# A change to a kernel

A Trainium2 kernel in raw Bass. Each change is traced through the code before it is run; then its result is given, and at the end why.

## The inputs

From the reference program:

~~~python
D_MODEL = 1024
BATCH = 1
SEQ = 512
DEPTH = 2
N_MIXERS = 2
N_REC_LAYERS = (DEPTH + 1) // 2
N_ATT_LAYERS = DEPTH // 2
EPS = 1e-6
D_RNN = D_MODEL
RG_BLOCKS = 4
RG_BW = D_RNN // RG_BLOCKS
CONV_W = 4
RG_C = 8.0
H_ATT = 16
D_QK = 64
D_V = 64
D_LAT = 128
H_IDX = 8
D_IDX = 64
TOPK_MAX = 256
Q_BLOCK = 128
ATT_SCALE = D_QK ** -0.5
IDX_W_SCALE = (H_IDX ** -0.5) * (D_IDX ** -0.5)
ATT_IN_SPLITS = [H_ATT * D_QK,
                 H_ATT * D_QK + D_LAT,
                 H_ATT * D_QK + D_LAT + H_IDX * D_IDX,
                 H_ATT * D_QK + D_LAT + H_IDX * D_IDX + D_IDX]
ATT_IN_DIM = ATT_IN_SPLITS[-1] + H_IDX
NUM_BUCKETS = 32
MAX_DISTANCE = 128
MAX_EXACT = NUM_BUCKETS // 2
D_FF = 4 * D_MODEL
DEPTH_2 = 1
GLA_HEADS = 4
GLA_KEY_DIM = D_MODEL // 2
GLA_VALUE_DIM = D_MODEL
GLA_HEAD_K = GLA_KEY_DIM // GLA_HEADS
GLA_HEAD_V = GLA_VALUE_DIM // GLA_HEADS
GATE_RANK = 16
GATE_NORMALIZER = 16.0
CHUNK = 64
POOL_GROUPS = 4
POOL_WIDTH = D_MODEL // 2
def setup_inputs(seed=0):
    out = dict(first_inputs(seed))
    for name, value in second_inputs(seed + 1).items():
        if name != "x":
            out[name + "_2"] = value
    return out
def setup_inputs(seed=0):
    import zlib
    import numpy as np
    out = dict(_drawn_inputs(seed))
    spreads = {}
    factors = {'rec_b_a': 8.0,
     'rec_b_x': 8.0,
     'att_kv_norm_g': 8.0,
     'rel_bias': 2.812,
     'b_decay_fwd_2': 4.916,
     'b_decay_bwd_2': 4.915,
     'gla_norm_2': 3.555,
     'pool_scale_2': 2.723,
     'norm_ffn_2': 2.672}
    for name, (base, spread) in spreads.items():
        noise = np.random.default_rng([zlib.crc32(name.encode()), seed]).standard_normal(out[name].shape)
        drawn = base * np.exp(spread * noise) if base else spread * noise
        out[name] = __import__('jax').numpy.asarray(drawn.astype(out[name].dtype))
    for name, factor in factors.items():
        out[name] = (out[name] * factor).astype(out[name].dtype)
    return out
~~~

## The kernel

This version passes the check below. Parts that the changes do not touch are left out, as marked.

~~~python
import concourse.bass as bass
from concourse import mybir
from contextlib import ExitStack
import numpy as np
F = mybir.dt.float32
R = mybir.dt.float32r
BF = mybir.dt.bfloat16
U32 = mybir.dt.uint32
ALU = mybir.AluOpType
ACT = mybir.ActivationFunctionType
KB = 1024
S = 512
FG = [(0, 8), (8, 8), (16, 6)]
class Ring:
# ... lines 15 to 23 left out
    def bank(self, label):
        return self.banks[self.place(label)[0]]
# ... lines 26 to 34 left out
    def put(self, label):
        return self.filled[self.place(label)[0]], 1
    def take(self, label):
        return self.emptied[self.place(label)[0]], 1
class Steps:
    def __init__(self, sem):
        self.sem, self.n = sem, 0
# ... lines 42 to 57 left out
def program(nc, I, out, scratch):
    ctx = ExitStack()
    def sem(name):
        return ctx.enter_context(nc.semaphore(name))
    base = (nc.sbuf_base + 255) // 256 * 256
    count = [0]
    def at(name, offset, shape, dt=F):
# ... lines 65 to 68 left out
        return nc.alloc_sbuf_tensor_at(f"{name}_{count[0]}", shape, dt, offset=base + offset)
# ... lines 70 to 74 left out
    Ahi = at("Ahi", o_ahi, [128, 8, S], R)
    Alo = at("Alo", o_alo, [128, 8, S], R)
    stage = [at("stage", o_stage + i * 8 * KB, [128, 8, 256]) for i in range(2)]
    whi = [at("whi", o_whi + i * 8 * KB, [128, 8, 256], R) for i in range(2)]
    wlo = [at("wlo", o_wlo + i * 8 * KB, [128, 8, 256], R) for i in range(2)]
    ro2_hi, ro2_lo = at("ro2_hi", o_ahi + 8 * KB, [128, 8, 256], R), at("ro2_lo", o_alo + 8 * KB, [128, 8, 256], R)
# ... lines 81 to 90 left out
    def pool(name, kb, shape, dt=F):
        return at(name, o_pool + kb * KB, shape, dt)
    def f32(ap):
        return ap.bitcast(F)
# ... lines 95 to 113 left out
    ring = Ring(banks[:6], [sem(f"s_full{i}") for i in range(6)], [sem(f"s_free{i}") for i in range(6)])
# ... lines 115 to 182 left out
    for label, n0 in ((("Q", 0), Q0), (("K", 0), K0), (("V", 0), V0), (("V", 1), V0 + 256), (("Q", 1), Q0 + 256), (("R", 0), R0),
                      (("K", 1), K0 + 256), (("R", 1), R0 + 256), (("GA", 0), GA0), (("V", 2), V0 + 512), (("R", 2), R0 + 512),
                      (("GA", 1), GA0 + 256), (("V", 3), V0 + 768), (("R", 3), R0 + 768), (("GA", 2), GA0 + 512), (("GA", 3), GA0 + 768)):
# ... lines 186 to 236 left out
    for m in range(8):
# ... lines 238 to 241 left out
        if m == 3:
            ring.add(("uk", 0), ("uk", 1))
    ring.add(*[("K", c) for c in range(8)])
    for t in range(34):
        if t < 32:
            ring.add(("s", 2 * t), ("s", 2 * t + 1))
        if t < 8:
            ring.add(("val", t // 2, t % 2))
# ... lines 250 to 258 left out
    pair(("K", 0), ("qk", 1), ("qk", 3))
# ... lines 260 to 262 left out
    for h in range(4):
# ... lines 264 to 266 left out
        else:
            ring.add(("on", h - 1, 0), ("on", h - 1, 1))
            pair(("R", h), ("r", 2 * h), ("r", 2 * h + 1))
        between = ("R", 0) if h == 0 else ("GA", h - 1)
# ... lines 271 to 276 left out
        if h == 0:
            pair(("K", 1), ("qk", 5), ("qk", 7))
# ... lines 279 to 303 left out
    blocks(("fd", 2), 7)
    ring.add(*[("y", 0, j) for j in range(4)], ("fd", 2, 7), *[("y", 1, j) for j in range(4)], "rt2")
    u_end["fd", 2, 3] = ("fd", 2, 7)
    ends = [u_end[label] for label, u in sorted(u_of.items(), key=lambda x: x[1])]
    s_v0, s_v1, s_v2, s_xin = sem("s_v0"), sem("s_v1"), sem("s_v2"), [sem(f"s_xin{b}") for b in range(4)]
    s_const = sem("s_const")
    CONST = {name: i + 1 for i, name in enumerate(["ident0", "identb0", "ones", "onesc", "eps", "ident", "identb",
                                                   "maskf0", "maskb0", "maskf1", "masks", "maskb1", "maskb2"])}
    s_ahi, s_alo = sem("s_ahi"), sem("s_alo")
    FILL = {"rec": 0, "mlp0": 8, "att": 16, "mlp1": 24, "gla": 32, "ffn": 40}
    s_sq = sem("s_sq")
    SQ = {"mlp0": 0, "att": 8, "mlp1": 16, "ffn": 24, "out": 32}
    s_rstd = sem("s_rstd")
    RSTD = {"mlp0": 1, "att": 2, "mlp1": 3, "gla": 4, "ffn": 5}
    s_dve, s_act = sem("s_dve_steps"), sem("s_act_steps")
    s_ssq, s_ssd, s_diag, s_vec = sem("s_ssq"), sem("s_ssd"), sem("s_diag"), sem("s_vec")
    s_xc, s_xch, s_xcl, s_spl, s_spl2 = sem("s_xc"), sem("s_xch"), sem("s_xcl"), sem("s_spl"), sem("s_spl2")
    s_v, s_dec, s_a2, s_w1, s_r, s_ux, s_scan = (sem(n) for n in ("s_v", "s_dec", "s_a2", "s_w1", "s_r", "s_ux", "s_scan"))
    s_gelu, s_tap = sem("s_gelu"), sem("s_tap")
    s_mix, s_yh, s_yl = sem("s_mix"), sem("s_yh"), sem("s_yl")
    s_q, s_hhi, s_hlo = sem("s_q"), sem("s_hhi"), sem("s_hlo")
    s_uk, s_uv, s_sc, s_oh, s_kk = (sem(n) for n in ("s_uk", "s_uv", "s_sc", "s_oh", "s_kk"))
    s_g = [sem(f"s_g{i}") for i in range(2)]
    s_kkd, s_csq, s_c = (sem(n) for n in ("s_kkd", "s_csq", "s_c"))
    s_pen, s_found = [sem(f"s_pen{j}") for j in range(4)], sem("s_found")
    s_sco = [sem(f"s_sco{j}") for j in range(4)]
# ... lines 330 to 335 stand in the diff
    s_abs, s_ln, s_cum, s_ex, s_ke, s_qe, s_xl, s_exl, s_kd = (sem(n) for n in (
        "s_abs", "s_ln", "s_cum", "s_ex", "s_ke", "s_qe", "s_xl", "s_exl", "s_kd"))
    s_st, s_o, s_osq, s_gno, s_gns, s_on, s_o2h, s_o2l = (sem(n) for n in ("s_st", "s_o", "s_osq", "s_gno", "s_gns", "s_on", "s_o2h", "s_o2l"))
    s_rth, s_sr, s_ta, s_m, s_uz, s_po = (sem(n) for n in ("s_rth", "s_sr", "s_ta", "s_m", "s_uz", "s_po"))
    s_m2, s_mg, s_mgh, s_mgl = (sem(n) for n in ("s_m2", "s_mg", "s_mgh", "s_mgl"))
    s_ft, s_fgate, s_fu = sem("s_ft"), sem("s_fgate"), sem("s_fu")
    s_y, s_rtok, s_sq7, s_yt = sem("s_y"), sem("s_rtok"), sem("s_sq7"), sem("s_yt")
    s_out = [sem(f"s_out{j}") for j in range(4)]
    xtok = pool("xtok", 0, [128, 4, 1024])
    xsq = pool("xsq", 16, [128, 1024])
    diag = pool("diag", 20, [128, 4, 128])
    ssq = pool("ssq", 22, [128, 8])
    xsd = pool("xsd", 24, [128, 1024])
    NT = 94
    sqt, sqa, std, rstd = (pool(n, NT + 2 * i, [128, S]) for i, n in enumerate(("sqt", "sqa", "std", "rstd")))
    gt = [pool("gt", 102 + 2 * i, [128, S]) for i in range(2)]
    XC = pool("XC", 0, [128, 8, S])
    XCh, XCl = pool("XCh", 16, [128, 8, S], R), pool("XCl", 32, [128, 8, S], R)
    G = pool("G", 48, [128, 8, S])
    pads = [pool("pads", 84 + 2.25 * i, [128, 3 + S]) for i in range(3)]
    TR = pool("TR", 64, [128, 8, S])
    U = pool("U", 32, [128, 8, S])
    YSh, YSl = pool("YSh", 16, [128, 8, S], R), pool("YSl", 32, [128, 8, S], R)
    tmp = [pool("tmp", 80 + 2 * i, [128, S]) for i in range(6)]
    Hhi = [pool("Hhi", 32 * i, [128, 8, S], R) for i in range(2)]
    Hlo = [pool("Hlo", 16 + 32 * i, [128, 8, S], R) for i in range(2)]
    ht = [pool("ht", 64 + 2 * i, [128, S]) for i in range(4)]
    hq = [pool("hq", 72 + 2 * i, [128, S]) for i in range(4)]
    KT, VT = at("KT", o_ahi, [128, 8, S]), at("VT", o_alo, [128, 4, 1024])
    OSh, OSl = pool("OSh", 0, [128, 8, S], R), pool("OSl", 16, [128, 8, S], R)
    qi = pool("qi", 32, [128, 4, S])
    kk = pool("kk", 40, [128, S])
    rel = [pool("rel", 42 + 2 * i, [128, S]) for i in range(4)] + [pool("rel", 18 + 2 * i, [128, S]) for i in range(4)]
    w_uk = pool("w_uk", 50, [128, 8, 128])
    GB = pool("GB", 32, [128, 16, S])
    QT = pool("QT", 64, [128, 8, S])
    pt = [pool("pt", kb, [128, S]) for kb in (80, 82, 94, 96)] + [at("pt", o_stage + (8 + 2 * i) * KB, [128, S]) for i in range(4)]
    pt0 = [pool("pt0", 2 * i + 1.5, [128, 128]) for i in range(8)]
# ... lines 374 to 380 stand in the diff
    wiT = pool("wiT", 91.5, [128, S])
    wit = pool("wit", 93.5, [128, 4, 8])
# ... lines 383 to 388 stand in the diff
    sqb, sqt2 = gt
    QK = pool("QK", 0, [128, 8, S])
    V = pool("V", 16, [128, 4, 4, 256])
    lr = pool("lr", 32, [96, S])
    CM = pool("CM", 34, [128, 8, 64])
    wdec = pool("wdec", 36, [96, 512])
    SR = pool("SR", 48, [128, 8, S])
    O2h, O2l = pool("O2h", 48, [128, 8, S], R), pool("O2l", 0, [128, 8, S], R)
    t1_, t2_, cum, qe, ke = ([pool(n, 64 + 12 * d + 2 * i, [128, S]) for d in range(2)] for i, n in enumerate(("t1", "t2", "cum", "qe", "ke")))
    sc_t = [pool("sc_t", 74 + 12 * d, [128, 4, 128]) for d in range(2)]
    kdt = [pool("kdt", 72 + 12 * d, [128, 4, 128]) for d in range(2)]
    ST = [pool("ST", 88, [128, 7, 256]), pool("ST", 40, [128, 7, 256])]
    On = pool("On", 96, [128, 4, 256])
    rth = [pool("rth", 102 + 2 * i, [128, S]) for i in range(2)]
    TA = pool("TA", 16, [128, 8, S])
    M = pool("M", 80, [128, 8, S])
    MGh, MGl = pool("MGh", 64, [128, 8, S], R), pool("MGl", 32, [128, 8, S], R)
    pooled = pool("pooled", 64, [128, 4, S])
    w_pool = pool("w_pool", 72, [128, 4, 256])
    invc = pool("invc", 76, [128, S])
    upad = [pool("upad", 32 + 2.25 * i, [128, 16 + S + 16]) for i in range(2)]
    us = [pool("us", 36.5 + 2.25 * i, [128, 16 + S + 16]) for i in range(2)]
    rr = [pool("rr", 41 + 2 * i, [128, S]) for i in range(2)]
    fg = [pool("fg", 64 + 2 * i, [128, S]) for i in range(4)]
    fu = [pool("fu", 72 + 2 * i, [128, S]) for i in range(4)]
    ft = [pool("ft", 80 + 2 * i, [128, S]) for i in range(4)]
# ... lines 415 to 443 left out
    def whole(u):
        return max(k.stop for k, _, _ in units[u]), max(n.stop for _, n, _ in units[u])
# ... lines 446 to 471 left out
    def gpsimd_program(e):
        def lo(u):
# ... lines 474 to 476 left out
            e.tensor_tensor(lo_of(u)[:, 0:nk, 0:n], stage[s][:, 0:nk, 0:n], f32(hi_of(u)[:, 0:nk, 0:n]), ALU.subtract).then_inc(s_lo[s], 1)
# ... lines 478 to 526 left out
        for m in range(8):
            square("att", m, ring.free(("dn", 0, 3, m)))
        e.wait_ge(*ring.full(("dn", 0, 3, 7)))
        e.dma_start(w_uk[:, :, :], I["att_w_uk"][0, :, :, :].rearrange("(c a) d l -> (a d) c l", a=2)).then_inc(s_uk, 16)
        e.dma_start(rb[:, :], I["rel_bias"]).then_inc(s_oh, 16)
        e.dma_start(oh[:, :], I["onehot"]).then_inc(s_oh, 16)
        e.wait_ge(s_kkd, 1)
        e.dma_start(kk[64:128, :], kk[0:64, :]).then_inc(s_kk, 16)
        e.wait_ge(*ring.free("c"))
        e.tensor_tensor(cvar[:, :], cT[:, :], cT[:, :], ALU.mult).then_inc(s_csq, 1)
        lo(49)
        e.wait_ge(*ring.free("root_a"))
        e.dma_start(w_uv[:, :, :], I["att_w_uv"][0, :, :, :].rearrange("h c v -> c h v")).then_inc(s_uv, 16)
        def causal(j, *ready):
            d = work[:, wk_off[j] + j * 128:wk_off[j] + (j + 1) * 128]
            e.wait_ge(*ready)
            e.affine_select(out=d, in_=d, compare_op=ALU.is_ge, fill=-3.0e38, base=0, pattern=[[-1, 128]], channel_multiplier=1).then_inc(s_sco[j], 1)
        def add_score(j, h):
            nk = (j + 1) * 128
            wsl = work[:, wk_off[j]:wk_off[j] + nk]
            e.wait_ge(s_relw, (3 if j == 3 else 11) + h)
            if h > 1:
                e.wait_ge(*scored((j, h - 1)))
            e.tensor_tensor(wsl, wsl, rel[h][:, 0:nk], ALU.add).then_inc(s_relp, 1)
        causal(1, *scored((1, 7)))
        e.wait_ge(*ring.free(("gv", 0)))
# ... lines 553 to 558 stand in the diff
            add_score(3, h)
        causal(3, *scored((3, 7)))
        lo(52)
        for h in range(1, 8):
            add_score(0, h)
        causal(0, *scored((0, 7)))
        def bias_load(h0, h1, i):
            src = bass.AP(scratch.tensor, 640 * h0, [[1, 128], [640, h1 - h0], [1, S]])
            e.dma_start(GB[:, h0:h1, :], src).then_inc(s_g[i], 16)
        e.wait_ge(*ring.full(("uk", 1)))
        e.wait_ge(*ring.full(("dot", 0, 7)))
        e.wait_ge(s_sc, 16)
        bias_load(0, 8, 0)
        bias_load(8, 16, 1)
        def penalty(j):
            wsl, psl = work[:, wk_off[j]:wk_off[j] + (j + 1) * 128], pen[:, wk_off[j]:wk_off[j] + (j + 1) * 128]
            if j:
                e.wait_ge(s_found, (j + 1) * 16 - 16)
                e.tensor_scalar(psl, wsl, -3.2e38, -1e30, ALU.is_gt, ALU.mult).then_inc(s_pen[j], 1)
            else:
                e.wait_ge(s_sco[0], 1)
                e.tensor_scalar(psl, wsl, -2.9e38, -1e30, ALU.is_lt, ALU.mult).then_inc(s_pen[j], 1)
        penalty(0)
        penalty(1)
        lo(53)
        lo(54)
# ... lines 585 to 645 left out
    def tensor_program(e):
# ... lines 647 to 655 left out
        def three(ps, hi, lo, rh, rl, first, last):
            e.matmul(ps, hi, rh, start=first, stop=False)
            e.matmul(ps, hi, rl, start=False, stop=False)
            return e.matmul(ps, lo, rh, start=False, stop=last)
        def product(label, s, c0_, hi, lo, nk=8, k0=0, ka=0, width=128, ready=None, n0=0):
            ps = begin(label)
            for k in range(nk):
                if ready is not None:
                    e.wait_ge(ready, n0 + ka + k + 1)
                i = three(ps[0:width, :], hi_of(s)[:, k0 + k, c0_:c0_ + width], lo_of(s)[:, k0 + k, c0_:c0_ + width],
                          hi[:, ka + k, :], lo[:, ka + k, :], k == 0, k == nk - 1)
            i.then_inc(*ring.put(label))
# ... lines 668 to 674 left out
        def transposes(label, parts, ident_=ident):
# ... lines 676 to 678 left out
            t.then_inc(*ring.put(label))
        def root(label, fill):
            ps = begin(label)
            e.wait_ge(s_sq, SQ[fill] + 8)
            e.matmul(ps[:, :], ones[:, :], sqa[:, :], start=True, stop=True).then_inc(*ring.put(label))
# ... lines 684 to 694 left out
        ps = begin("v0")
        e.transpose(ps[:, 0:16], rows0[:, :], ident[0:16, 0:16]).then_inc(*ring.put("v0"))
# ... lines 697 to 699 left out
        ps = begin("v1")
        e.wait_ge(s_v1, 16 * len(small1))
        e.transpose(ps[:, 0:nr1], rows1[0:nr1, :], ident[0:nr1, 0:nr1]).then_inc(*ring.put("v1"))
        def first_root():
# ... lines 704 to 707 left out
            t.then_inc(*ring.put("root_x"))
        def other_columns():
            ps = begin("v2")
            e.wait_ge(s_v2, 16 * len(small2))
            e.transpose(ps[:, 0:nr2], rows2[0:nr2, :], ident[0:nr2, 0:nr2]).then_inc(*ring.put("v2"))
        def first_product(m, half):
            cols = slice(256 * half, 256 * half + 256)
            ps = ring.bank(("xr", m)) if half else begin(("xr", m))
            for k in range(8):
                if m == 0:
                    e.wait_ge(s_alo if half else s_alo_a, k + 1)
                i = three(ps[:, cols], whi[0][:, k, m * 128:(m + 1) * 128], wlo[0][:, k, m * 128:(m + 1) * 128], Ahi[:, k, cols], Alo[:, k, cols], k == 0, k == 7)
            if half:
                i.then_inc(*ring.put(("xr", m)))
# ... lines 722 to 740 left out
        for half in range(2):
            for m in range(4):
# ... lines 743 to 746 left out
                for k in range(4 * half, 4 * half + 4):
                    if m == 0:
                        e.wait_ge(s_yl, k + 1)
                    i = three(ps[:, :], hi_of(s)[:, k, m % 2 * 128:m % 2 * 128 + 128], lo_of(s)[:, k, m % 2 * 128:m % 2 * 128 + 128],
                              YSh[:, k, :], YSl[:, k, :], k == 0, k == 7)
                if half:
                    i.then_inc(*ring.put(("ro", m)))
# ... lines 754 to 768 left out
        ps = begin("wit")
# ... lines 770 to 772 left out
        t.then_inc(*ring.put("wit"))
        ps = begin("cn")
        e.wait_ge(s_csq, 1)
        e.matmul(ps[:, :], ones[:, :], cvar[:, :], start=True, stop=True).then_inc(*ring.put("cn"))
        def dots_of(group):
            for label in group:
                _, j, h = label
                nk, p0 = (j + 1) * 128, (h % 2) * 64
                ps = begin(label)
                e.wait_ge(*ring.free(("qi", h // 2)))
                e.matmul(ps[:, 0:nk], qi[p0:p0 + 64, h // 2, j * 128:(j + 1) * 128], kk[p0:p0 + 64, 0:nk],
                         start=True, stop=True).then_inc(*ring.put(label))
        e.wait_ge(s_kk, 16)
        dots_of(dot_groups[0])
        s = take_unit(("qi", 1))
        product(("qi", 2), s, 0, Ahi, Alo)
        product(("qi", 3), s, 128, Ahi, Alo)
        dots_of(dot_groups[1])
        e.wait_ge(s_oh, 32)
        for i in range(2):
            ps = begin(("gv", i))
            e.matmul(ps[0:16, 0:320], rb[:, :], oh[:, i * 320:(i + 1) * 320], start=True, stop=True).then_inc(*ring.put(("gv", i)))
        for m in range(8):
            if m < 6:
                dots_of(dot_groups[m + 2])
            if m % 2 == 0:
                s = take_unit(("q", m // 2))
            product(("q", m), s, m % 2 * 128, Ahi, Alo)
            if m == 3:
# ... lines 802 to 819 stand in the diff
            if t % 8 == 0:
                e.wait_ge(s_pen[j], 1)
            for i in (2 * t, 2 * t + 1):
                h = tiles[i][1]
                p0 = (h % 2) * 64
                ps = begin(("s", i))
                if j == 0:
                    e.wait_ge(*ring.free(("K", h // 2)))
                    e.wait_ge(*ring.free(("q", h // 2)))
                e.matmul(ps[:, 0:nk], QT[p0:p0 + 64, h // 2, j * 128:(j + 1) * 128], KT[p0:p0 + 64, h // 2, 0:nk], start=True, stop=False)
            for i in (2 * t, 2 * t + 1):
                e.matmul(ring.bank(("s", i))[:, 0:nk], identb[:, :], pen[:, wk_off[j]:wk_off[j] + nk], start=False, stop=True).then_inc(*ring.put(("s", i)))
        def turn_p(i):
            j, h = tiles[i]
            e.wait_ge(s_p, i + 1)
            transposes(("t", i), [p_of(i)[:, k * 128:(k + 1) * 128] for k in range(j + 1)])
        def gather(t):
            j, h = tiles[2 * t]
            g, c = t // 4, t % 4
            if t % 4 == 0 and g >= 2:
                e.wait_ge(s_osl, g - 1)
            if t % 4 == 0:
                e.wait_ge(*ring.free(("val", j, h // 8)))
            e.wait_ge(*ring.free(("t", 2 * t)))
            e.wait_ge(*ring.free(("t", 2 * t + 1)))
            for k in range(j + 1):
# ... lines 846 to 850 left out
        def out_half(m, half):
# ... lines 852 to 855 left out
            for k in range(4 * half, 4 * half + 4):
                i = three(ps[:, :], hi_of(s)[:, k, m % 2 * 128:m % 2 * 128 + 128], lo_of(s)[:, k, m % 2 * 128:m % 2 * 128 + 128],
                          OSh[:, k, :], OSl[:, k, :], k == 0, k == 7)
            if half:
                i.then_inc(*ring.put(("wo", m)))
# ... lines 861 to 889 left out
        ps = begin("ss")
        e.wait_ge(s_tsp, 14)
        e.matmul(ps[:, :], ones[:, :], sqa[:, :], start=True, stop=True).then_inc(*ring.put("ss"))
        ps = begin("ss2")
        e.matmul(ps[:, :], ones[:, :], sqb[:, :], start=True, stop=True).then_inc(*ring.put("ss2"))
        s = take_unit(("K", 0))
        product(("qk", 1), s, 0, Ahi, Alo)
        product(("qk", 3), s, 128, Ahi, Alo)
        ps = begin("rt")
# ... lines 899 to 901 left out
        t.then_inc(*ring.put("rt"))
        def decays(h):
# ... lines 904 to 906 left out
            for d in range(2):
                ps = begin(("z", h, d))
                e.matmul(ps[:, :], wdec[64 * d:64 * d + 32, h * 128:(h + 1) * 128], lr[64 * d:64 * d + 32, :], start=True, stop=True).then_inc(*ring.put(("z", h, d)))
        def values(h):
            s = take_unit(("V", h))
            for jj in range(2):
                ps = begin(("v", h, jj))
                for j in (2 * jj, 2 * jj + 1):
                    for k in range(8):
                        t = three(ps[:, (j % 2) * 256:(j % 2 + 1) * 256], Ahi[:, k, j * 128:(j + 1) * 128], Alo[:, k, j * 128:(j + 1) * 128],
                                  hi_of(s)[:, k, :], lo_of(s)[:, k, :], k == 0, k == 7)
                t.then_inc(*ring.put(("v", h, jj)))
        def scores(h):
            for d in range(2):
# ... lines 921 to 925 left out
                t.then_inc(*ring.put(("sc", h, d)))
# ... lines 927 to 929 left out
        def states(h, g):
            for d in range(2):
# ... lines 932 to 935 left out
                for par in range(2):
# ... lines 937 to 940 left out
                    t.then_inc(*ring.put(("kv", h, g, d, par)))
# ... lines 942 to 966 left out
        for h in range(4):
# ... lines 968 to 972 left out
            else:
                turn_outputs(h - 1)
                s = take_unit(("R", h))
# ... lines 976 to 978 left out
            s = take_unit(("R", 0) if h == 0 else ("GA", h - 1))
# ... lines 980 to 985 left out
            if h == 0:
                s = take_unit(("K", 1))
# ... lines 988 to 999 left out
        for c in range(8):
            ps = begin(("pb", c))
            e.wait_ge(s_po, c // 2 + 1)
            e.matmul(ps[:, :], w_pool[:, c // 2, (c % 2) * 128:(c % 2 + 1) * 128], pooled[:, c // 2, :], start=True, stop=True).then_inc(*ring.put(("pb", c)))
# ... lines 1004 to 1020 left out
        for j in range(4):
# ... lines 1022 to 1025 left out
            t.then_inc(*ring.put(("y", 0, j)))
# ... lines 1027 to 1032 left out
        ps = begin("rt2")
# ... lines 1034 to 1039 left out
        t.then_inc(*ring.put("rt2"))
        e.wait_ge(s_y, 8)
        for j in range(4):
            e.transpose(ring.bank(("y", 1, j))[:, 384:512], Y[:, 7, j * 128:(j + 1) * 128], ident[:, :]).then_inc(*ring.put(("y", 1, j)))
    def scalar_program(e):
        st = Steps(s_act)
        def hi(u):
# ... lines 1047 to 1051 left out
            e.activation(hi_of(u)[:, 0:nk, 0:n], stage[s][:, 0:nk, 0:n], ACT.Copy).then_inc(s_hi, 1)
        def scaled_hi(m, gc):
            e.activation(Ahi[:, m, :], X[:, m, :], ACT.Identity, scale=gc).then_inc(s_ahi, 1)
        def std_of(label, n):
            e.wait_ge(*ring.full(label))
            e.activation(std[:, :], ring.bank(label)[:, :], ACT.Sqrt, bias=epsc[:, 0:1], scale=1.0 / n).then_inc(*ring.take(label))
        def copy_x(j):
            label = ("x", j, 0)
            e.wait_ge(*ring.full(label))
            e.activation(X[:, 0:4, j * 128:(j + 1) * 128], ring.bank(label)[:, :].rearrange("p (c t) -> p c t", c=4), ACT.Copy).then_inc(*ring.take(label))
# ... lines 1062 to 1072 left out
        e.activation(whi[0][:, :, 0:128], stage[0][:, :, 0:128], ACT.Copy).then_inc(s_hi_a, 1)
# ... lines 1074 to 1077 left out
        e.activation(whi[0][:, :, 128:256], stage[0][:, :, 128:256], ACT.Copy).then_inc(s_hi, 1)
# ... lines 1079 to 1100 left out
        def gates(n):
            for g in range(2):
                for j in range(2):
                    c, label = 2 * n + j, ("ga", n, g, j)
                    e.wait_ge(*ring.full(label))
                    if g == 0:
                        e.activation(TR[:, c, :], ring.bank(label)[:, :], ACT.Tanh, bias=half[:, c:c + 1], scale=0.5).then_inc(*ring.take(label))
                    else:
                        if c > 1:
                            e.wait_ge(s_v, c - 1)
                        e.activation(tmp[c % 2][:, :], ring.bank(label)[:, :], ACT.Tanh, bias=half[:, 8 + c:9 + c], scale=0.5).then_inc(*ring.take(label))
        first_tap(0)
        for m in range(8):
# ... lines 1114 to 1120 left out
            e.activation(XCh[:, m, :], XC[:, m, :], ACT.Copy).then_inc(s_xch, 1)
# ... lines 1122 to 1131 left out
        def y_high(c):
            e.wait_ge(s_mix, c + 1)
            e.activation(YSh[:, c, :], XC[:, c, :], ACT.Copy).then_inc(s_yh, 1)
# ... lines 1135 to 1193 left out
                        step(m)
        def for_attention(m):
            if m == 0:
                e.wait_ge(*ring.full(("up", 0, 3, 7)))
            scaled_hi(m, c0(1, m))
        mlp(0, for_attention)
        hi(u_of["ckw"] + 1)
        std_of("root_a", 1024)
        hi(u_of["qi", 0] + 1)
        hi(u_of["qi", 1] + 1)
        e.wait_ge(*ring.full("cn"))
        e.activation(cvar[:, :], ring.bank("cn")[:, :], ACT.Sqrt, bias=epsc[:, 0:1], scale=1.0 / 128).then_inc(*ring.take("cn"))
        def weighted(group):
            for label in group:
                _, j, h = label
                nk = (j + 1) * 128
                e.wait_ge(*ring.full(label))
                if label not in dot_groups[0] + dot_groups[1]:
                    e.wait_ge(*scored(dots[dots.index((j, h)) - 8]))
                e.activation(rel[h][:, 0:nk], ring.bank(label)[:, 0:nk], ACT.Relu).then_inc(*ring.take(label))
                if h == 0 or j in (3, 0):
                    if j == 1:
                        e.wait_ge(*ring.free("wit"))
                    e.wait_ge(*ring.free(label))
                    to = rel[h][:, 0:nk] if h else work[:, wk_off[j]:wk_off[j] + nk]
                    e.activation(to, rel[h][:, 0:nk], ACT.Copy, scale=wit[:, j, h:h + 1]).then_inc(s_relw, 1)
# ... lines 1220 to 1225 stand in the diff
        for m in range(8):
            if m < 6:
# ... lines 1228 to 1238 stand in the diff
            e.activation(KT[:, c, :], ring.bank(("K", c))[:, :], ACT.Copy, scale=64 ** -0.5).then_inc(*ring.take(("K", c)))
        def copy_values(j):
            label = ("val", j, 0)
            e.wait_ge(*ring.full(label))
            e.activation(VT[:, j, 0:512], ring.bank(label)[:, :], ACT.Copy).then_inc(*ring.take(label))
        def exponent(i):
            j, h = tiles[i]
            p = p_of(i)
            e.wait_ge(*ring.free(("s", i)))
            e.activation(p, p, ACT.Exp, bias=stat[:, i % 8, 0:1], scale=-1.0, accum_out=stat[:, i % 8, 1:2]).then_inc(s_exp, 1)
        def copy_pT(i):
            j, h = tiles[i]
            e.wait_ge(*ring.full(("t", i)))
            if i > 3:
                e.wait_ge(s_pv, i - 3)
            e.activation(pT[i % 4][:, 0:j + 1, :].rearrange("p a c -> p (a c)"), ring.bank(("t", i))[:, 0:(j + 1) * 128], ACT.Copy).then_inc(*ring.take(("t", i)))
        def copy_out_hi(g):
            j, c0_ = g // 2, g % 2 * 4
            e.wait_ge(s_pv, 8 * g + 8)
            e.activation(OSh[:, c0_:c0_ + 4, j * 128:(j + 1) * 128], banks[6 + g % 2][:, :].rearrange("p (c q) -> p c q", c=4), ACT.Copy).then_inc(s_osh, 1)
        for t in range(32 + 3):
            if t == 0:
                copy_values(0)
            if t < 32:
                exponent(2 * t)
                exponent(2 * t + 1)
# ... lines 1265 to 1294 left out
        hi(u_of["K", 0] + 1)
        hi(u_of["K", 0] + 2)
# ... lines 1297 to 1321 left out
        def copy_v(h):
            if h == 0:
                e.wait_ge(*ring.free("rt"))
            for jj in range(2):
                label = ("v", h, jj)
                e.wait_ge(*ring.full(label))
                e.activation(V[:, h, 2 * jj, :], ring.bank(label)[:, 0:256], ACT.Copy, scale=rtok[:, 2 * jj:2 * jj + 1]).then_inc(*st.inc())
                e.wait_ge(*st.now())
                e.activation(V[:, h, 2 * jj + 1, :], ring.bank(label)[:, 256:512], ACT.Copy, scale=rtok[:, 2 * jj + 1:2 * jj + 2]).then_inc(*ring.take(label))
        def copy_kdt(h):
            for d in range(2):
                e.wait_ge(*ring.full(("kt", h, d)))
                e.activation(kdt[d][:, :, :].rearrange("p a c -> p (a c)"), ring.bank(("kt", h, d))[:, :], ACT.Copy).then_inc(*ring.take(("kt", h, d)))
# ... lines 1335 to 1358 left out
        def out_scaled(h):
            e.wait_ge(s_gns, h + 1)
            for j in range(4):
                e.activation(On[:, j, :], banks[6 + j // 2][:, j % 2 * 256:j % 2 * 256 + 256], ACT.Copy, scale=oss[:, 4 + j:5 + j]).then_inc(s_on, 1)
        def out_hi(h):
            for c in (2 * h, 2 * h + 1):
                e.wait_ge(*ring.free(("on", h, c - 2 * h)))
                e.activation(O2h[:, c, :], QK[:, c, :], ACT.Copy).then_inc(s_o2h, 1)
# ... lines 1367 to 1372 left out
        for h in range(4):
            copy_kdt(h)
            if h == 0:
                hi(u_of["Q", 1] + 1)
                hi(u_of["R", 0] + 1)
                half_tanh(0)
            else:
                hi(u_of["R", h] + 1)
# ... lines 1381 to 1391 left out
            if h == 0:
                hi(u_of["K", 1] + 1)
# ... lines 1394 to 1416 left out
        def merged(m):
            e.wait_ge(s_mg, m + 1)
            e.activation(MGh[:, m, :], TA[:, m, :], ACT.Copy, scale=0.5).then_inc(s_mgh, 1)
# ... lines 1420 to 1432 left out
        def ffn_up(g):
            for j in range(0, FG[g][1], 2):
# ... lines 1435 to 1442 left out
                for i in range(2):
# ... lines 1444 to 1447 left out
                    e.activation(Hhi[g % 2][:, j + i, :], fu[n % 4][:, :], ACT.Copy).then_inc(s_hhi, 1)
        ffn_up(0)
        for g in range(3):
            if g < 2:
                ffn_up(g + 1)
            for what, m in product_order(8):
                if what == "w" and u_of["fd", g, m] + 1 < len(units):
                    hi(u_of["fd", g, m] + 1)
                if what == "e" and g == 2:
# ... lines 1457 to 1460 left out
                    if m == 6:
                        for j in range(4):
                            label = ("y", 0, j)
                            e.wait_ge(*ring.full(label))
                            e.activation(YT[:, j, 0:512], ring.bank(label)[:, :], ACT.Copy).then_inc(*ring.take(label))
                        e.activation(oss[:, 7:8], epsc[:, 0:1], ACT.Sqrt).then_inc(*st.inc())
        e.wait_ge(*ring.full("rt2"))
        e.activation(rtok[:, :], ring.bank("rt2")[:, 0:4], ACT.Sqrt, bias=epsc[:, 0:1], scale=1.0 / 1024).then_inc(*ring.take("rt2"))
        e.wait_ge(s_rtok, 1)
        for j in range(4):
            label = ("y", 1, j)
            e.wait_ge(*ring.full(label))
            e.activation(YT[:, j, 512:1024], ring.bank(label)[:, :], ACT.Copy, scale=rtok[:, j:j + 1]).then_inc(*ring.take(label))
    def vector_program(e):
        st = Steps(s_dve)
        def lo(u):
# ... lines 1477 to 1481 left out
            e.tensor_tensor(lo_of(u)[:, 0:nk, 0:n], stage[s][:, 0:nk, 0:n], f32(hi_of(u)[:, 0:nk, 0:n]), ALU.subtract).then_inc(s_lo[s], 1)
        def scaled_lo(fill, m, gc):
            e.wait_ge(s_ahi, FILL[fill] + m + 1)
            e.scalar_tensor_tensor(Alo[:, m, :], X[:, m, :], gc, f32(Ahi[:, m, :]), ALU.mult, ALU.subtract).then_inc(s_alo, 1)
        def add_x(label, m):
            e.wait_ge(*ring.full(label))
            e.tensor_tensor(X[:, m, :], X[:, m, :], ring.bank(label)[:, :], ALU.add).then_inc(*ring.take(label))
        def scale_out(dst, label):
            e.wait_ge(*ring.full(label))
            e.tensor_tensor(dst, ring.bank(label)[0:dst.shape[0], :], rstd[0:dst.shape[0], :], ALU.mult).then_inc(*ring.take(label))
# ... lines 1492 to 1495 left out
        def copy_x(j):
            label = ("x", j, 1)
            e.wait_ge(*ring.full(label))
            e.tensor_copy(X[:, 4:8, j * 128:(j + 1) * 128], ring.bank(label)[:, :].rearrange("p (c t) -> p c t", c=4)).then_inc(*ring.take(label))
        def first_lo(half):
            cols = slice(256 * half, 256 * half + 256)
            for c in range(8):
                e.wait_ge(s_ahi if half else s_ahi_a, c + 1)
                e.scalar_tensor_tensor(Alo[:, c, cols], X[:, c, cols], c0(0, c), f32(Ahi[:, c, cols]), ALU.mult, ALU.subtract).then_inc(s_alo if half else s_alo_a, 1)
        copy_x(0)
        e.wait_ge(*ring.full("v0"))
        e.tensor_copy(cols0[:, :], ring.bank("v0")[:, 0:16]).then_inc(*ring.take("v0"))
        copy_x(1)
        e.wait_ge(s_hi_a, 1)
        e.tensor_tensor(wlo[0][:, :, 0:128], stage[0][:, :, 0:128], f32(whi[0][:, :, 0:128]), ALU.subtract).then_inc(s_lo_a, 1)
# ... lines 1511 to 1513 left out
        e.tensor_tensor(wlo[0][:, :, 128:256], stage[0][:, :, 128:256], f32(whi[0][:, :, 128:256]), ALU.subtract).then_inc(s_lo[0], 1)
        e.wait_ge(*ring.full("v1"))
        e.tensor_copy(cols1[:, 0:nr1], ring.bank("v1")[:, 0:nr1]).then_inc(*ring.take("v1"))
# ... lines 1517 to 1538 left out
        e.tensor_copy(rstd[:, :], ring.bank("root_x")[:, :]).then_inc(*ring.take("root_x"))
        def xc_low(m):
            e.wait_ge(s_xch, m + 1)
            e.tensor_tensor(XCl[:, m, :], XC[:, m, :], f32(XCh[:, m, :]), ALU.subtract).then_inc(s_xcl, 1)
# ... lines 1543 to 1549 left out
        for m in range(8):
# ... lines 1551 to 1555 left out
            if m == 3:
                e.wait_ge(*ring.full("v2"))
                e.tensor_copy(cols2[:, 0:nr2], ring.bank("v2")[:, 0:nr2]).then_inc(*ring.take("v2"))
# ... lines 1559 to 1561 left out
            if m == 2:
# ... lines 1563 to 1565 left out
                e.tensor_tensor(spl[:, 16:24], spl[:, 16:24], spl[:, 0:8], ALU.subtract).then_inc(*st.inc())
# ... lines 1567 to 1603 left out
        def y_low(*blocks_):
            for c in blocks_:
                e.wait_ge(s_yh, c + 1)
                e.tensor_tensor(YSl[:, c, :], XC[:, c, :], f32(YSh[:, c, :]), ALU.subtract).then_inc(s_yl, 1)
# ... lines 1608 to 1662 left out
        def mlp(l, step):
            def up(g):
                for what, m in product_order(8):
# ... lines 1666 to 1669 left out
                    if what == "e":
# ... lines 1671 to 1675 left out
                        e.scalar_tensor_tensor(ht[n % 4][:, :], ring.bank(label)[:, :], 0.0, rstd[:, :], ALU.max, ALU.mult).then_inc(*ring.take(label))
                        e.wait_ge(s_q, 32 * l + n + 1)
                        e.wait_ge(s_hhi, 32 * l + n + 1)
                        e.tensor_tensor(Hlo[g % 2][:, m, :], hq[n % 4][:, :], f32(Hhi[g % 2][:, m, :]), ALU.subtract).then_inc(s_hlo, 1)
# ... lines 1680 to 1696 left out
        scale_out(cT[:, :], "c")
        e.wait_ge(*ring.full("kw"))
        e.tensor_tensor(kk[0:64, :], ring.bank("kw")[0:64, :], rstd[0:64, :], ALU.mult).then_inc(s_kkd, 1)
        e.scalar_tensor_tensor(wiT[64:72, :], ring.bank("kw")[64:72, :], float(8 ** -0.5 * 64 ** -0.5), rstd[64:72, :], ALU.mult, ALU.mult).then_inc(*ring.take("kw"))
# ... lines 1701 to 1703 left out
        e.tensor_copy(wit[:, :, :], ring.bank("wit")[:, 0:32].rearrange("p (j h) -> p j h", h=8)).then_inc(*ring.take("wit"))
# ... lines 1705 to 1710 left out
            e.scalar_tensor_tensor(wsl, rel[h][:, 0:nk], wit[:, j, h:h + 1], wsl, ALU.mult, ALU.add).then_inc(s_rel, 1)
        for h in range(1, 4):
            score(1, h)
        e.wait_ge(*ring.free("cn"))
        e.reciprocal(cvar[:, :], cvar[:, :]).then_inc(*st.inc())
        scale_out(qi[:, 2, :], ("qi", 2))
        e.wait_ge(*st.now())
        e.scalar_tensor_tensor(cT[:, :], cT[:, :], c1("kvg"), cvar[:, :], ALU.mult, ALU.mult).then_inc(s_c, 1)
        scale_out(qi[:, 3, :], ("qi", 3))
        for h in range(4, 8):
            score(1, h)
        def rounds():
            for j in (1, 2, 3):
                nk = (j + 1) * 128
                wsl = work[:, wk_off[j]:wk_off[j] + nk]
                e.wait_ge(s_sco[j], 1)
                for i in range(16):
                    if i or j > 1:
                        e.wait_ge(s_found, 16 * (j - 1) + i)
                    e.max(t8[:, 0, :], wsl).then_inc(*st.inc())
                    e.wait_ge(*st.now())
                    e.match_replace(wsl, t8[:, 0, :], wsl, -3.4e38).then_inc(s_found, 1)
                    yield
        search = rounds()
        for m in range(8):
            scale_out(QT[:, m, :], ("q", m))
# ... lines 1737 to 1743 stand in the diff
            nk = (j + 1) * 128
            p, s4, label = p_of(i), stat[:, i % 8, :], ("s", i)
            e.wait_ge(*ring.full(label))
            if j == 0 and h in (0, 8):
                e.wait_ge(s_g[h // 8], 16)
            if i > 7:
                e.wait_ge(*ring.full(("t", i - 8)))
            if i == 16:
                e.wait_ge(*ring.full(("val", 3, 1)))
            e.tensor_tensor_reduce(out=p, in0=ring.bank(label)[:, 0:nk], in1=GB[:, h, 127 + 128 * j::-1], scale=-1.0, scalar=3.0e38,
                                   op0=ALU.add, op1=ALU.min, accum_out=s4[:, 0:1]).then_inc(*ring.take(label))
        def over_sum(i):
            e.wait_ge(s_exp, i + 1)
            e.reciprocal(stat[:, i % 8, 2:3], stat[:, i % 8, 1:2]).then_inc(s_rec, 1)
        def copy_pT(i):
            e.wait_ge(*ring.full(("t", i)))
            e.wait_ge(s_pv, i - 3)
            e.tensor_copy(pT[i % 4][:, :, :].rearrange("p a c -> p (a c)"), ring.bank(("t", i))[:, :]).then_inc(*ring.take(("t", i)))
        def out_lo(g):
            j, c0_ = g // 2, g % 2 * 4
            rows = slice(j * 128, (j + 1) * 128)
            e.wait_ge(s_osh, g + 1)
            e.tensor_tensor(OSl[:, c0_:c0_ + 4, rows], banks[6 + g % 2][:, :].rearrange("p (c q) -> p c q", c=4), f32(OSh[:, c0_:c0_ + 4, rows]),
                            ALU.subtract).then_inc(s_osl, 1)
        def copy_values(j):
            label = ("val", j, 1)
            e.wait_ge(*ring.full(label))
            e.tensor_copy(VT[:, j, 512:1024], ring.bank(label)[:, :]).then_inc(*ring.take(label))
        for t in range(32 + 3):
            if t < 32:
                soften(2 * t)
                if t:
                    over_sum(2 * t - 1)
                soften(2 * t + 1)
                over_sum(2 * t)
            if t == 32:
                over_sum(63)
            if 2 <= t < 34 and by_dve(2 * t - 3):
# ... lines 1782 to 1790 stand in the diff
            if t >= 7 and (t - 7) % 4 == 0:
                out_lo((t - 7) // 4)
        out_lo(7)
        for what, m in product_order(8):
            if what == "w":
                lo(u_of["wo", m] + 1)
            if what == "e":
                add_x(("wo", m), m)
                e.wait_ge(*ring.free(("wo", m)))
                scaled_lo("mlp1", m, c1("mlp1", m))
        e.tensor_tensor(gfm[:, :], c1("fin1", 0, 8), c2("mix2", 0, 8), ALU.mult).then_inc(s_vec, 1)
        mlp(1, lambda m: scaled_lo("gla", m, gfm[:, m:m + 1]))
        lo(u_of["lr"] + 1)
        lo(u_of["Q", 0] + 1)
        e.wait_ge(s_std, 1)
        e.tensor_scalar(sqt2[:, :], ring.bank("ss")[:, :], 1e-6 / 1024, 1e-12, ALU.mult, ALU.add).then_inc(*ring.take("ss"))
        e.wait_ge(*ring.full("ss2"))
        e.wait_ge(*ring.free("ss"))
        e.scalar_tensor_tensor(sqb[:, :], ring.bank("ss2")[:, :], 1.0 / 1024, sqt2[:, :], ALU.mult, ALU.add).then_inc(*ring.take("ss2"))
        e.wait_ge(s_var, 1)
        e.reciprocal(rstd[:, :], sqt2[:, :]).then_inc(s_rstd, 1)
        e.wait_ge(s_rstd, RSTD["gla"])
        scale_out(lr[:, :], "lr")
        scale_out(QK[:, 0, :], ("qk", 0))
        scale_out(QK[:, 2, :], ("qk", 2))
        lo(u_of["K", 0] + 1)
# ... lines 1817 to 1819 left out
        e.tensor_copy(rtok[:, :], ring.bank("rt")[:, 0:4]).then_inc(*ring.take("rt"))
        for d in range(2):
            e.memset(sc_t[d][:, :, :], 0.0).then_inc(s_sz, 1)
        lo(u_of["K", 0] + 2)
        def decays(h):
            for d in range(2):
# ... lines 1826 to 1828 left out
                e.tensor_scalar(t1_[d][:, :], ring.bank(("z", h, d))[:, :], negb[:, d * 4 + h:d * 4 + h + 1], 0.0, ALU.add, ALU.min).then_inc(*ring.take(("z", h, d)))
            for d in range(2):
# ... lines 1831 to 1833 left out
                e.tensor_tensor(x[:, :], x[:, :], l[:, :], ALU.subtract).then_inc(*st.inc())
# ... lines 1835 to 1840 left out
        def queries(h):
            e.wait_ge(*ring.free(("qk", 2 * h)))
            for d in range(2):
# ... lines 1844 to 1851 left out
                e.tensor_tensor(xv, last.unsqueeze(2).broadcast_to([128, 8, 64]), cv, ALU.subtract).then_inc(s_xl, 1)
        def masked(h):
# ... lines 1854 to 1858 left out
            for d in range(2):
# ... lines 1860 to 1864 left out
                for j in range(4):
                    i = e.copy_predicated(sc_t[h % 2][:, j, :], mk, ring.bank(label)[:, j * 128:(j + 1) * 128])
                    if j == 3:
                        i.then_inc(*ring.take(label))
        def states(h, g):
            for d in range(2):
                order = state_order[d]
                where = {n: (("kv", h, g, d, par), i) for par in range(2) for i, n in enumerate(state_pairs(g, d, par))}
                for n in order[4 * g:4 * g + 4]:
# ... lines 1874 to 1882 left out
                    op.then_inc(*(ring.take(label) if state_frees(i) else (s_st, 1)))
# ... lines 1884 to 1899 left out
        def gated(h):
            e.wait_ge(s_kd, 2 * h + 2)
            for x in range(2):
# ... lines 1903 to 1905 left out
                e.scalar_tensor_tensor(QK[:, c, :], ring.bank(label)[:, :], gnh[:, c:c + 1], SR[:, c, :], ALU.mult, ALU.mult).then_inc(*ring.take(label))
        def gated_lo(h):
            for c in (2 * h, 2 * h + 1):
                e.wait_ge(s_o2h, c + 1)
                e.tensor_tensor(O2l[:, c, :], QK[:, c, :], f32(O2h[:, c, :]), ALU.subtract).then_inc(s_o2l, 1)
# ... lines 1911 to 1917 left out
        for h in range(4):
# ... lines 1919 to 1923 left out
            else:
                lo(u_of["R", h] + 1)
# ... lines 1926 to 1931 left out
            else:
                lo(u_of["R", 0] + 1)
# ... lines 1934 to 1944 left out
            if h == 0:
                lo(u_of["K", 1] + 1)
# ... lines 1947 to 1967 left out
        for what, m in product_order(4):
            if what == "w":
                lo(u_of["u", m] + 1)
            if what == "e":
# ... lines 1972 to 1984 left out
                e.tensor_tensor(pooled[:, m, :], pooled[:, m, :], up[:, W:W + S], ALU.subtract).then_inc(s_po, 1)
        def branch(m):
# ... lines 1987 to 1989 left out
            e.scalar_tensor_tensor(TA[:, m, :], TA[:, m, :], 1.0, ring.bank(label)[:, :], ALU.add, ALU.mult).then_inc(*ring.take(label))
        def merged_lo(m):
            e.wait_ge(s_mgh, m + 1)
            e.scalar_tensor_tensor(MGl[:, m, :], TA[:, m, :], 0.5, f32(MGh[:, m, :]), ALU.mult, ALU.subtract).then_inc(s_mgl, 1)
# ... lines 1994 to 1997 left out
        for c in range(8):
# ... lines 1999 to 2001 left out
            e.scalar_tensor_tensor(M[:, c, :], M[:, c, :], 1.0, ring.bank(label)[:, :], ALU.add, ALU.mult).then_inc(*ring.take(label))
# ... lines 2003 to 2017 left out
        def ffn_up(g):
            for j in range(0, FG[g][1], 2):
# ... lines 2020 to 2031 left out
                for i in range(2):
                    n, label = fcount[g, j + i], ("fu", g, j + i)
                    e.wait_ge(*ring.full(label))
                    e.scalar_tensor_tensor(fu[n % 4][:, :], ring.bank(label)[:, :], 0.5, rstd[:, :], ALU.mult, ALU.mult).then_inc(*ring.take(label))
                    e.wait_ge(s_hhi, 64 + n + 1)
                    e.tensor_tensor(Hlo[g % 2][:, j + i, :], fu[n % 4][:, :], f32(Hhi[g % 2][:, j + i, :]), ALU.subtract).then_inc(s_hlo, 1)
# ... lines 2038 to 2094 left out
~~~

## The check

Each version is built for the chip and then run in the instruction-level simulator with its race detector on. The run must end, and the outputs must be finite and agree with the reference within bounds. A version can fail by a data race, a semaphore race, a deadlock, NaN or inf, wrong values, a read of memory that it has not written, or a refusal by the build. The simulator fills memory that was never written with NaN and refuses most reads of bytes that still belong to an earlier tile.

## Change 1, to the kernel above

~~~diff
--- before.py
+++ after.py
@@ -330,6 +330,7 @@
     s_rel, s_relp, s_relw = sem("s_rel"), sem("s_relp"), sem("s_relw")
     s_exp, s_rec, s_p, s_pv = (sem(n) for n in ("s_exp", "s_rec", "s_p", "s_pv"))
     s_osh, s_osl = sem("s_osh"), sem("s_osl")
+    s_ch, s_cl, s_ukh, s_uvh, s_uvl = (sem(n) for n in ("s_ch", "s_cl", "s_ukh", "s_uvh", "s_uvl"))
     s_tsa, s_tsp = sem("s_tsa"), sem("s_tsp")
     s_wd, s_wp, s_ic, s_cm = sem("s_wd"), sem("s_wp"), sem("s_ic"), sem("s_cm")
     s_std, s_var, s_x2, s_sz = sem("s_std"), sem("s_var"), sem("s_x2"), sem("s_sz")
@@ -374,7 +375,8 @@
     pT = [pool("pT", 98 + 2 * i, [128, 4, 128]) for i in range(4)]
     cT = pool("cT", 80, [128, S])
     cvar = pool("cvar", 82, [128, S])
-    ukT = pool("ukT", 102, [128, 8, 128])
+    chi, clo = pool("chi", 82, [128, S], R), pool("clo", 80, [128, S], R)
+    ukh, ukl = pool("ukh", 102, [128, 8, 128], R), pool("ukl", 98, [128, 8, 128], R)
     wk_off = [0, 128, 384, 768]
     work = pool("work", 84, [128, 1280])
     pen = pool("pen", 89, [128, 1280], BF)
@@ -383,6 +385,7 @@
     t8 = pool("t8", 93.625, [128, 3, 8])
     stat = pool("stat", 93.75, [128, 8, 4])
     w_uv = pool("w_uv", 94, [128, 16, 64])
+    uvh, uvl = pool("uvh", 26, [128, 16, 64], R), pool("uvl", 94, [128, 16, 64], R)
     rb = pool("rb", 58, [32, 16])
     oh = pool("oh", 60, [32, 640])
     gv = pool("gv", 102, [16, 640])
@@ -553,6 +556,8 @@
         e.wait_ge(*ring.free(("gv", 1)))
         e.dma_start(scratch, gv[:, :]).then_inc(s_sc, 16)
         lo(50)
+        e.wait_ge(s_uvh, 1)
+        e.tensor_tensor(uvl[:, :, :], w_uv[:, :, :], f32(uvh[:, :, :]), ALU.subtract).then_inc(s_uvl, 1)
         causal(2, *scored((2, 7)))
         lo(51)
         for h in range(1, 8):
@@ -802,18 +807,18 @@
                 e.wait_ge(s_uk, 16)
                 for i in range(2):
                     transposes(("uk", i), [w_uk[:, 4 * i + c, :] for c in range(4)])
-        e.wait_ge(s_c, 1)
+        e.wait_ge(s_cl, 1)
         e.wait_ge(*ring.free(("uk", 0)))
         e.wait_ge(*ring.free(("uk", 1)))
         for c in range(8):
             ps = begin(("K", c))
-            e.matmul(ps[:, :], ukT[:, c, :], cT[:, :], start=True, stop=True).then_inc(*ring.put(("K", c)))
+            three(ps[:, :], ukh[:, c, :], ukl[:, c, :], chi[:, :], clo[:, :], True, True).then_inc(*ring.put(("K", c)))
         def values_of(j, i):
             ps = begin(("val", j, i))
             if j == 0 and i == 0:
-                e.wait_ge(s_uv, 16)
-            e.matmul(ps[:, :], cT[:, j * 128:(j + 1) * 128], w_uv[:, 8 * i:8 * i + 8, :].rearrange("p h v -> p (h v)"),
-                     start=True, stop=True).then_inc(*ring.put(("val", j, i)))
+                e.wait_ge(s_uvl, 1)
+            three(ps[:, :], chi[:, j * 128:(j + 1) * 128], clo[:, j * 128:(j + 1) * 128], uvh[:, 8 * i:8 * i + 8, :].rearrange("p h v -> p (h v)"),
+                  uvl[:, 8 * i:8 * i + 8, :].rearrange("p h v -> p (h v)"), True, True).then_inc(*ring.put(("val", j, i)))
         def logits(t):
             j = tiles[2 * t][0]
             nk = (j + 1) * 128
@@ -1220,6 +1225,8 @@
         weighted(dot_groups[0])
         weighted(dot_groups[1])
         hi(u_of["q", 0] + 1)
+        e.wait_ge(s_uv, 16)
+        e.activation(uvh[:, :, :], w_uv[:, :, :], ACT.Copy).then_inc(s_uvh, 1)
         for i in range(2):
             e.wait_ge(*ring.full(("gv", i)))
             e.activation(gv[:, i * 320:(i + 1) * 320], ring.bank(("gv", i))[0:16, 0:320], ACT.Copy).then_inc(*ring.take(("gv", i)))
@@ -1228,11 +1235,14 @@
                 weighted(dot_groups[m + 2])
             if m % 2 == 0 and m:
                 hi(u_of["q", m // 2] + 1)
+            if m == 1:
+                e.wait_ge(s_c, 1)
+                e.activation(chi[:, :], cT[:, :], ACT.Copy).then_inc(s_ch, 1)
             if m == 3:
                 e.wait_ge(s_sc, 16)
                 for i in range(2):
                     e.wait_ge(*ring.full(("uk", i)))
-                    e.activation(ukT[:, 4 * i:4 * i + 4, :].rearrange("p a c -> p (a c)"), ring.bank(("uk", i))[:, :], ACT.Copy).then_inc(*ring.take(("uk", i)))
+                    e.activation(ukh[:, 4 * i:4 * i + 4, :].rearrange("p a c -> p (a c)"), ring.bank(("uk", i))[:, :], ACT.Copy).then_inc(s_ukh, 1)
         hi(u_of["wo", 0] + 1)
         for c in range(8):
             e.wait_ge(*ring.full(("K", c)))
@@ -1737,7 +1747,17 @@
             for h in range(4):
                 if m < 2 and (m or h):
                     score(2, 4 * m + h)
-            for _ in range((4, 4, 7, 8, 4, 4, 4, 3)[m]):
+            if m == 2:
+                e.wait_ge(s_ch, 1)
+                e.tensor_tensor(clo[:, :], cT[:, :], f32(chi[:, :]), ALU.subtract).then_inc(s_cl, 1)
+            if m == 3:
+                next(search)
+                next(search)
+                for i in range(2):
+                    e.wait_ge(s_ukh, i + 1)
+                    e.tensor_tensor(ukl[:, 4 * i:4 * i + 4, :].rearrange("p a c -> p (a c)"), ring.bank(("uk", i))[:, :],
+                                    f32(ukh[:, 4 * i:4 * i + 4, :]).rearrange("p a c -> p (a c)"), ALU.subtract).then_inc(*ring.take(("uk", i)))
+            for _ in range((4, 4, 7, 5, 3, 4, 4, 3)[m]):
                 next(search)
         def soften(i):
             j, h = tiles[i]
@@ -1782,9 +1802,9 @@
                 copy_pT(2 * t - 3)
             if t < 8 and t % 2 == 1:
                 copy_values(t // 2)
-            if t in (2, 5, 8, 10, 12, 14, 16, 17, 18, 19):
+            if t in (2, 5, 8, 10, 12, 14, 16, 17, 18, 19, 20, 21):
                 next(search)
-            if t == 20:
+            if t == 22:
                 wsl = work[:, wk_off[3]:wk_off[3] + S]
                 e.wait_ge(s_found, 48)
                 e.tensor_scalar(pen[:, wk_off[3]:wk_off[3] + S], wsl, -3.2e38, -1e30, ALU.is_gt, ALU.mult).then_inc(s_pen[3], 1)
~~~

### Trace

1. The diff, in order.
 - Five semaphores: `s_ch, s_cl, s_ukh, s_uvh, s_uvl`.
 - `ukT` goes. `chi` is at pool 82 KB, `clo` at 80, `ukh` at 102, `ukl` at 98; `uvh` is at 26 and `uvl` at 94.
 - GpSimd: waits `s_uvh`, writes `uvl`.
 - TensorE: K and val products become `three`, with waits on `s_cl` and `s_uvl`.
 - ScalarE: writes `uvh` before the `gv` copies, `chi` at m == 1, `ukh` at m == 3.
 - VectorE: writes `clo` at m == 2 and `ukl` at m == 3; search counts change, two more search steps run in the later loop, and the j = 3 penalty moves to t == 22.

2. Search steps. Before: 4+4+7+8+4+4+4+3 = 38, plus 10 later, gives 48 = 3 × 16. After: the tuple (4,4,7,5,3,4,4,3) sums to 34, plus two explicit `next` calls at m == 3 is 36, plus 12 later is 48. The penalty at t == 22 waits `s_found` 48 after t = 21 has made the last step. The generator is not exhausted. `logits` asks for `s_pen[3]` at t = 24, and VectorE reaches the penalty after softening tiles 44 and 45, which belong to t = 22. No circle is seen in the printed lines.

3. `chi` and `clo`. Each is 512 × 4 = 2 KB. `chi` at 82 to 84 is the storage of `cvar`. Does ScalarE write it while VectorE still reads `cvar`? ScalarE does `e.wait_ge(s_c, 1)`, and `s_c` is raised by the very instruction that reads `cvar` last; TensorE's `cn` read came before it. `clo` overwrites `cT` at the same addresses, elementwise, after `s_ch` says the ScalarE read is finished. TensorE waits `s_cl`, which follows `s_ch`. This closes.

4. `uvh` and `uvl`. Each is 16 × 64 × 4 = 4 KB. `uvh` covers 26 to 30. The upper `rel` tiles cover 18 to 26, so they stop at its start. Inside `OSl` (16 to 32) the range is columns c = 5 and 6. The first `OSl` write there is `out_lo(1)` at t = 11. VectorE has already waited `ring.full(("val", 3, 1))` at i == 16, and that is the last product that reads `uvh`. The same wait protects `uvl`, `clo` and `chi`, whose bytes `pt` reuses at 94, 96, 80 and 82. `uvl` is written in place after `s_uvh`, and `s_uvh` follows the ScalarE read of `w_uv` after `s_uv` 16. TensorE waits `s_uvl`.

5. Could the GpSimd wait on `s_uvh` hang? GpSimd issues the `w_uv` DMA long before. ScalarE writes `uvh` before its two `gv` copies, and GpSimd has waited on both `gv` banks before it reaches this wait. It is already met.

6. `ukh`, 8 × 128 × 4 = 4 KB at 102 to 106, takes the bytes of `ukT`. `gv` is at 102, and ScalarE waits `s_sc` 16 before writing, so the scratch DMA has read `gv`. The bank of `("uk", i)` is released by VectorE's subtract alone, after `s_ukh` i + 1, so both readers are done at the release, and TensorE's wait on the two releases covers `ukh` and `ukl`. One PSUM input and one SBUF input is legal for VectorE. ScalarE and VectorE reads of the bank are ordered by `s_ukh`.

7. VectorE at m == 3 waits for ScalarE's `ukh`, which needs TensorE's `uk` transposes after product `("q", 3)`. The VectorE scores that ScalarE waits for up to there come from `score(1, ...)`, issued before the loop, and `score(2, ...)`, issued at m < 2, and the search's first j = 2 step waits `s_sco[2]`, which GpSimd raises after scores already issued. No cycle is visible.

8. `ukl` at 98. It covers 98 to 102: blocks 0 to 3 at 98 to 100, blocks 4 to 7 at 100 to 102. Who else owns these bytes at that moment? `NT = 94` and `sqt, sqa, std, rstd = (pool(n, NT + 2 * i, ...)`: `sqt` 94, `sqa` 96, `std` 98, `rstd` 100. So the second half of `ukl` is exactly `rstd`, 100 to 102. `std` is spent once its reciprocal exists; `rstd` is the question. In the old layout the uk matrix began at 102, beyond it, and `pT[1]` at 100 is used only in the later tile loop.

9. Is `rstd` still live at m == 3? The VectorE loop is `for m in range(8): scale_out(QT[:, m, :], ("q", m))`, and `scale_out` multiplies the bank by `rstd[0:dst.shape[0], :]`. For m = 0 to 3 the value is the attention reciprocal root. In trip m = 3, after `scale_out(QT[:, 3, :])`, the new code runs i = 0 (98 to 100) and i = 1, whose destination `ukl[:, 4:8, :]` is 100 to 102. Trips m = 4 to 7 then read those 2 KB as `rstd`. No printed line recomputes `rstd` between: `RSTD` has one `att` value and the next is `mlp1`.

10. Can an unseen order rescue it? Both the write and the later reads are on VectorE, in program order, which the Trainium skill describes as a strict FIFO queue. Its warning that a same-engine read-after-write may be stale does not help: five further search steps, each with `wait_ge(*st.now())`, stand between i = 1 and m = 4. TensorE cannot delay the write either. The overwrite occurs on every schedule.

11. Effect. `ukl` blocks 4 to 7 hold the rounding residue of the uk weights: small finite numbers, many perhaps zero. `QT` rows m = 4 to 7, which are heads 8 to 15 (h // 2 = m), become query × residue, near zero and with no relation to the right scale. Those heads' logits lose their q·k term and keep only bias and mask. The softmax stays finite, since the mask and `GB` are unaffected. With `att_kv_norm_g` multiplied by 8, the keys are large, so the missing term matters. Half of the attention heads give different outputs. The bytes were written, so a never-written read is not the form; the kernel aliases tiles throughout by offset.

12. Weighing. Semaphores, bank releases and search counts close. The one fault is certain: `ukl` lands on the live `rstd`, and `scale_out` for m = 4 to 7 multiplies by it. A race report on the alias is less likely, since one engine does both with completion waits between. The forecast is a finite but wrong result.

Verdict before the run: it gives wrong values (chance of passing: 4 in 100).

### Result

The version read memory that it had not written, or went out of bounds.

~~~text
RuntimeError: Attempt to read data for sbuf tensor rstd_41_89 (id: 46) accessed memory that's potentially conflicting with
  - ukl_115_163 (line 69, 
~~~

## Trying a fix

Steps 8 and 9 found it: the refused read is of rstd_41_89 (id: 46) at 100 to 102 KB, and the conflicting owner ukl_115_163 is ukl at 98 to 102. The message is cut after "(line 69, ". Pool 12 to 16 is idle until the softmax tiles.

~~~diff
--- before.py
+++ after.py
@@ -377,5 +377,5 @@
     cvar = pool("cvar", 82, [128, S])
     chi, clo = pool("chi", 82, [128, S], R), pool("clo", 80, [128, S], R)
-    ukh, ukl = pool("ukh", 102, [128, 8, 128], R), pool("ukl", 98, [128, 8, 128], R)
+    ukh, ukl = pool("ukh", 102, [128, 8, 128], R), pool("ukl", 12, [128, 8, 128], R)
     wk_off = [0, 128, 384, 768]
     work = pool("work", 84, [128, 1280])
~~~

At 12 to 16 ukl spares rstd. The earlier Hhi[0] is spent after the third MLP group. The later pt0[6], pt0[7] and OSh columns 6 and 7 follow the K products: soften waits for a score matmul that TensorE issues after all eight. The risk is a left-out user of 0 to 16, or a second fault beyond trip m = 4 that the refusal hid. Bank releases and search counts stay as traced. Chance of passing: 84 in 100.

The patched version passed the check.

The pass confirms that moving `ukl` to pool 12 to 16 KB ends the refusal on `rstd`, and no second fault appeared; the patched version was not run on a chip. It cures the fault: `rstd` keeps its bytes, every product and wait stays, and no order is added. That 12 to 16 is idle rests partly on left-out lines, `p_of` among them; the passing check supports it.

## Why change 1 failed

The deciding rule comes from the stated check: for most reads, bytes that have passed to another tile may not be read under the old name until they are written under that name again. Before the change, `scale_out` was safe in all eight trips because `ukT` began at 102, where `rstd` ends.

A chip would be harmed too (not run): by the code, `QT` blocks 4 to 7 would be multiplied by rounding residue.

The trace in hindsight. Steps 8 to 10 found the right bytes, the right write and the right later reads. The forecast went wrong in steps 11 and 12. Step 11 says "The bytes were written, so a never-written read is not the form; the kernel aliases tiles throughout by offset." It assumed that aliasing by offset makes any later read acceptable.

The ordinary reuse in this kernel writes a tile under its own name before reading it: `std_of` writes `std`, and `pt` is written by the softening step before the exponent reads it. Here `rstd` is read again with no new write under its name. That difference was visible in `rstd[0:dst.shape[0], :]`, and it makes the refusal come before any output is compared. The wrong values of step 11 describe what a chip would likely give, not the first failure under this check.

To carry over. When a new buffer is placed by offset over existing tiles, check for each tile beneath it whether any later read of the shared bytes under the old name comes before a rewrite of them under that name. If one does, this simulator refuses most such reads before wrong values can be compared.
